# A change to a kernel

A Trainium2 kernel in Tile. Each change is traced through the code before it is run; then its result is given, and at the end why.

## The inputs

From the reference program:

~~~python
D_MODEL = 1024
BATCH = 1
SEQ = 1024
DEPTH = 1
CHUNK = 64
N_MIXERS = 3
PLE_DIM = 256
EPS = 1e-6
MLA_HEADS = 16
MLA_Q_LORA = 384
MLA_KV_LORA = 256
MLA_NOPE = 64
MLA_ROPE = 32
MLA_V = 64
MLA_WIDTH = MLA_HEADS * MLA_V
MLA_IN = MLA_Q_LORA + MLA_KV_LORA + MLA_ROPE + MLA_WIDTH
ROPE_THETA = 10000.0
Q_BLOCK = 128
CONV_WIDTH = 3
CONV_DIM = D_MODEL
CONV_IN = 4 * CONV_DIM
MLSTM_HEADS = 4
MLSTM_INNER = 2 * D_MODEL
MLSTM_DV = MLSTM_INNER // MLSTM_HEADS
MLSTM_DK = MLSTM_DV // 2
MLSTM_IN = 2 * MLSTM_HEADS * MLSTM_DK + 3 * MLSTM_INNER + 2 * MLSTM_HEADS
A_DK = 128
A_DV = 128
A_HEADS = D_MODEL // (2 * A_DV)
CONV_K = 4
B_DK = 128
B_DV = 128
B_HEADS = D_MODEL // (2 * B_DV)
ROPE_BASE = 10000.0
N_GROUPS = 8
EXPERTS_PER_GROUP = 8
N_EXPERTS = N_GROUPS * EXPERTS_PER_GROUP
TOP_K = 2
D_EXPERT = 256
A_QK = A_HEADS * A_DK
A_V = A_HEADS * A_DV
A_CONV = 2 * A_QK + A_V
B_QK = B_HEADS * B_DK
B_V = B_HEADS * B_DV
D_MIX = A_V + B_V
D_IN = sum(IN_SIZES)
def setup_inputs(seed=0):
    out = dict(first_inputs(seed))
    for name, value in second_inputs(seed + 1).items():
        if name != "x":
            out[name + "_2"] = value
    return out
def setup_inputs(seed=0):
    import zlib
    import numpy as np
    out = dict(_drawn_inputs(seed))
    spreads = {}
    factors = {'norm_g': 6.865,
     'mla_q_norm': 8.0,
     'mla_kv_norm': 8.0,
     'norm_a_2': 3.854,
     'norm_b_2': 4.569,
     'ffn_norm_2': 2.705,
     'final_norm_2': 2.879}
    for name, (base, spread) in spreads.items():
        noise = np.random.default_rng([zlib.crc32(name.encode()), seed]).standard_normal(out[name].shape)
        drawn = base * np.exp(spread * noise) if base else spread * noise
        out[name] = jnp.asarray(drawn.astype(out[name].dtype))
    for name, factor in factors.items():
        out[name] = (out[name] * factor).astype(out[name].dtype)
    return out
~~~

## The kernel

This version passes the check below. Parts that the changes do not touch are left out, as marked.

~~~python
import math
from contextlib import ExitStack
import numpy as np
import concourse.bass as bass
import concourse.tile as tile
from concourse import mybir
from concourse._compat import with_exitstack
F32 = mybir.dt.float32
F32R = mybir.dt.float32r
I32 = mybir.dt.int32
F16 = mybir.dt.float16
AF = mybir.ActivationFunctionType
OP = mybir.AluOpType
AX = mybir.AxisListType
T = 1024
D = 1024
NB = 8
EPS = 1e-6
HEADS = 16
SCALE = 96.0 ** -0.5
BIG = 2.0 ** 100
V_NG, V_QN, V_KVN, V_FN, V_AN, V_FFN, V_CONV, V_INVF, V_SGN = 0, 8, 11, 13, 21, 29, 37, 85, 86
V_N = 87
C_ID, C_TRI, C_NEG, C_STRICT, C_N = 0, 1, 2, 3, 4
R_ALOG, R_DT, R_NA, R_NB, R_N = 0, 4, 8, 136, 648
NE = 64
GCAP, SLOTS, ECAP = 192, 192, 64
KEY = 1024.0
TABLES = (("t", 1, F16), ("k", 4, F16), ("w", 3, F32))
CT_G, CT_K, CT_T, CT_I, CT_N = 8, 264, 776, 784, 816
SLOTS_W = "BBBBEEEEAAAABBBBEEEEAAAAWWRFFFF"
def two_pi_parts(n=5, bits=7):
    rest, parts = 2.0 * math.pi, []
    for _ in range(n):
        e = math.floor(math.log2(abs(rest)))
        q = 2.0 ** (e - bits + 1)
        c = math.floor(rest / q) * q
        parts.append(c)
        rest -= c
    return parts
def merge(*threads):
    live = [[0.0, i, g, w] for i, (g, w) in enumerate(threads)]
    while live:
        t = min(live, key=lambda x: (x[0], x[1]))
        try:
            t[0] += next(t[2]) / t[3]
        except StopIteration:
            live.remove(t)
def both(*threads):
    live = [[0.0, i, t[0], t[1]] for i, t in enumerate(threads) if t]
    while live:
        t = min(live, key=lambda x: (x[0], x[1]))
        try:
            n = next(t[2])
            t[0] += n / t[3]
            yield n
        except StopIteration:
            live.remove(t)
def part(g, cost):
    while cost > 0:
        n = next(g)
        cost -= n
        yield n
def paced(g):
    for _ in g:
        yield 1
def lag(g, cost):
    yield cost
    yield from g
class Prog:
    def __init__(self, ctx, tc, a, out, dbg=None):
        self.ctx, self.tc, self.nc, self.a, self.out, self.dbg = ctx, tc, tc.nc, a, out, dbg
        self.cp = ctx.enter_context(tc.tile_pool(name="const", bufs=1))
        self.wp = ctx.enter_context(tc.tile_pool(name="w", bufs=2))
        self.ps = ctx.enter_context(tc.tile_pool(name="ps", bufs=1, space=bass.MemoryType.PSUM))
        self.n, self.nbufs = 0, {}
    def name(self, s):
        self.n += 1
        return f"{s}_{self.n}"
    def blk(self, tag, bufs, dt=F32, shape=(128, 1024), pool=None):
        pool = pool or self.bp
        bufs = self.nbufs.setdefault((id(pool), tag), bufs)
        return pool.tile(list(shape), dt, tag=tag, bufs=bufs, name=self.name(tag))
    def mm(self, shape=(128, 1024)):
        return self.ps.tile(list(shape), F32, tag="mm", bufs=2, name=self.name("mm"))
    def st(self, shape=(128, 512)):
        return self.ps.tile(list(shape), F32, tag="st", bufs=3, name=self.name("st"))
    def op_(self, shape=(128, 512)):
        return self.ps.tile(list(shape), F32, tag="o", bufs=1, name=self.name("o"))
    def split(self, src, hi, lo, gain=None):
        nc = self.nc
        if gain is None:
            nc.scalar.activation(hi, src, AF.Copy)
            nc.vector.tensor_tensor(lo, src, hi.bitcast(F32), op=OP.subtract)
        else:
            nc.scalar.activation(hi, src, AF.Copy, scale=gain)
            nc.vector.scalar_tensor_tensor(lo, src, gain, hi.bitcast(F32), op0=OP.mult, op1=OP.subtract)
    def wload(self, ap, w, eng=None, cuts=None, tiles=None):
        nc = self.nc
        raw = self.wp.tile([128, 1056], F32, tag="wraw", name=self.name("wraw"))
        hi, lo = tiles or [self.wp.tile([128, 1056], F32R, tag=t, name=self.name(t)) for t in ("whi", "wlo")]
# ... lines 102 to 113 left out
    def mm3(self, out, l, r, start, stop):
        t = self.nc.tensor
        t.matmul(out, l[0], r[0], start=start, stop=False)
        t.matmul(out, l[0], r[1], start=False, stop=False)
        t.matmul(out, l[1], r[0], start=False, stop=stop)
    def dense_t(self, w, act, ps=None):
        kt = len(act)
        ps = ps if ps is not None else self.mm()
        for k in range(kt):
            for h in range(2):
                s = slice(h * 512, h * 512 + 512)
                self.mm3(ps[:, s], [x[:, k * 128:(k + 1) * 128] for x in w],
                         [x[:, s] for x in act[k]], k == 0, k == kt - 1)
        return ps
    def add_sq(self, acc, sq):
        if acc:
            self.nc.gpsimd.tensor_tensor(acc[0], acc[0], sq, op=OP.add)
        else:
            acc.append(sq)
    def sum_cols(self, acc):
        nc, x = self.nc, acc[0]
        n = x.shape[1] // 128
        ps = self.st((128, 8))
        for b in range(n):
            nc.tensor.matmul(ps[:, b:b + 1], x[:, b * 128:(b + 1) * 128], self.ones[:, :1], start=True, stop=True)
        cols = self.small((128, n))
        nc.vector.tensor_copy(cols, ps[:, :n])
        return cols
    def small(self, shape, dt=F32, bufs=6):
        return self.cp.tile(list(shape), dt, tag=f"sm{shape[1:]}", bufs=bufs, name=self.name("sm"))
    def rsqrt(self, v, out=None, tmp=None):
        nc = self.nc
        n = v.shape[1]
        y, t = tmp or (self.small((128, n)), self.small((128, n)))
        nc.gpsimd.tensor_tensor(y, v, self.mhalf[:, :n], op=OP.pow)
        nc.vector.tensor_tensor(t, y, y, op=OP.mult)
        nc.vector.scalar_tensor_tensor(t, t, -0.5, v, op0=OP.mult, op1=OP.mult)
        r = out if out is not None else self.small((128, n))
        nc.vector.scalar_tensor_tensor(r, t, 1.5, y, op0=OP.add, op1=OP.mult)
        return r
    def rstd(self, ssq, d):
        v = self.small((128, ssq.shape[1]))
        self.nc.vector.tensor_scalar(v, ssq, 1.0 / d, EPS, op0=OP.mult, op1=OP.add)
        return self.rsqrt(v)
    def row(self, col, out=None):
        nc, n = self.nc, col.shape[1]
        r = out if out is not None else (self.blk("row", 2) if n == 8 else self.h5("row1", 2))
        for h in range(0, n, 4):
            ps = self.st((128, 4, 128))
            for b in range(4):
                nc.tensor.transpose(ps[:, b], col[:, h + b:h + b + 1].to_broadcast([128, 128]), self.ident)
            nc.scalar.activation(r[:, h * 128:(h + 4) * 128].rearrange("p (b t) -> p b t", b=4), ps, AF.Copy)
        return r
    def consts(self):
        nc, a = self.nc, self.a
        self.cst = self.cp.tile([128, C_N * 128], F32, name="cst")
        self.ident = self.cst[:, C_ID * 128:C_ID * 128 + 128]
        self.vec = self.cp.tile([128, V_N], F32, name="vec")
        nc.sync.dma_start(self.vec, a["vec"])
        self.ones = self.cp.tile([128, 128], F32, name="ones")
        nc.vector.memset(self.ones, 1.0)
        self.mhalf = self.cp.tile([128, 64], F32, name="mhalf")
        nc.vector.memset(self.mhalf, -0.5)
    def col(self, v, k=0):
        return self.vec[:, v + k:v + k + 1]
    def rope_tables(self):
# ... lines 180 to 186 left out
        nc.vector.tensor_scalar(ang, ang, self.col(V_INVF), None, op0=OP.mult)
# ... lines 188 to 197 left out
        nc.vector.tensor_scalar(sn, sn, self.col(V_SGN), None, op0=OP.mult)
        self.cosT, self.sinT = cs, sn
    def qk0(self, dt=F32):
        return self.blk("qk0", 8, dt, pool=self.o1)
    def phase1(self):
        nc, a = self.nc, self.a
        self.halfpi = self.cp.tile([128, 1], F32, name="halfpi")
# ... lines 205 to 284 left out
    def dense_k(self, ps, w, act, k):
        for h in range(2):
            s = slice(h * 512, h * 512 + 512)
            self.mm3(ps[h] if isinstance(ps, list) else ps[:, s], [x[:, k * 128:(k + 1) * 128] for x in w],
                     [x[:, s] for x in act[k]], k == 0, k == NB - 1)
# ... lines 290 to 304 left out
    def attention(self):
        nc, a, tc = self.nc, self.a, self.tc
        Q, K = [], []
# ... lines 308 to 323 left out
        V, RQ = {}, {}
# ... lines 325 to 358 left out
        W = {}
        def loads(p):
            if p < 8:
                W["q", p] = self.wload(a["wq"][p], 384)
                W["k", p] = self.wload(a["wk"][p], 256)
# ... lines 364 to 448 left out
            def finish(hf, acc):
                rs = self.st()
                for hh in range(2):
                    nc.tensor.matmul(rs[64 * hh:64 * hh + 64], self.twos, acc[:, hh], start=True, stop=True)
                yield 910
                rc = zs[hf]
                nc.scalar.activation(rc, rs, AF.Copy)
                for r in (slice(0, 256), slice(256, 512)):
                    nc.vector.reciprocal(rc[:, r], rc[:, r])
                nc.gpsimd.tensor_tensor(og[hf], og[hf], rc, op=OP.mult)
                if p < 7:
                    nc.sync.dma_start(self.og_d[p][:, hf * 512:hf * 512 + 512], og[hf])
                else:
                    self.og.setdefault(7, []).append(self.pair((self.A, self.B)[hf](), og[hf]))
                self.dump(f"og{p}_{hf}", og[hf])
# ... lines 464 to 475 left out
        def last():
            if self.pending:
                f, self.pending = self.pending, None
                yield from f
        def main2(p):
            m = main(p)
            for _ in range(6):
                yield next(m)
            yield from last()
            yield from m
        self.pending = None
        self.twos = self.cp.tile([128, 64], F32, name="twos")
        nc.vector.memset(self.twos, 2.0)
        def chain(*g):
            for x in g:
                yield from x
        def prologue():
            next(self.nkv)
            yield 0
            operands(0)
            W["r", 0] = self.wload(a["wr"][0], 384)
            for _ in rope_q(0):
                yield 180
            loads(0)
            yield from prep(0, 1500)
            yield from maxima(0)
# ... lines 502 to 507 left out
        def ahead(p, g):
            loads(p + 1)
            yield from prep(p + 1)
            if g < 4:
                n, w, c = (("v", a["wv"], 512), ("r", a["wr"], 384))[p % 2 == 0]
                W[n, g] = self.wload(w[g], c)
            yield from maxima(p + 1)
            if g < 4:
                yield from (values, rope_q)[p % 2 == 0](g)
# ... lines 517 to 526 left out
    def dump(self, name, ap, shape=None):
        if self.dbg:
            d = self.nc.dram_tensor("dbg_" + name, list(shape or ap.shape), F32, kind="ExternalOutput").ap()
            self.nc.sync.dma_start(d, ap)
    def half(self, tag="t", bufs=1, dt=F32, shape=(128, 4, 128)):
        bufs = self.nbufs.setdefault((id(self.bp), tag), bufs)
        return self.bp.tile(list(shape), dt, tag=tag, bufs=bufs, name=self.name(tag))
    def dram(self, shape, name):
        return self.dp.tile(list(shape), F32, name=name)
    def A(self, dt=F32R, shape=(128, 2, 512)):
        return self.blk("A", 8, dt, shape, pool=self.o2)
    def B(self, dt=F32R, shape=(128, 2, 512)):
        return self.blk("B", 8, dt, shape, pool=self.o2)
    def E(self, dt=F32R, shape=(128, 2, 512)):
        return self.blk("E", 8, dt, shape, pool=self.o3)
    def pair(self, t, src, gain=None):
        self.split(src, t[:, 0], t[:, 1], gain)
        return t
    def dense_h(self, w, act):
        ps = self.st()
        for k, x in enumerate(act):
            self.mm3(ps, [y[:, k * 128:(k + 1) * 128] for y in w], [x[:, 0], x[:, 1]], k == 0, k == len(act) - 1)
        return ps
    def h5(self, tag, bufs=2):
        return self.half(tag, bufs, shape=(128, 512))
    def ple(self):
        nc, a, bp = self.nc, self.a, self.bp
        U = lambda t, b: self.u_(t, b, bp, shape=(128, 512))
        hv = lambda h: slice(h * 512, h * 512 + 512)
        C = lambda: self.blk("C", 8, F32R, (128, 2, 512))
# ... lines 557 to 626 left out
    def ld(self):
        return self.blk("ld", 2, pool=self.p2l)
    def og_pair(self, k):
        t = self.ld()
        self.nc.sync.dma_start(t, self.og_d[k])
        self.og[k] = [self.pair((self.A, self.B)[h](), t[:, h * 512:h * 512 + 512]) for h in range(2)]
    def ple_start(self):
        self.h, self.og = ([], []), {}
        self.rc, self.r2 = (self.o2.tile([128, 8], F32, name=n) for n in ("rc", "r2"))
        self.first = [(self.wload(self.a["wo"][m], 1024), self.mm()) for m in range(2)]
# ... lines 637 to 646 left out
    def ple_third(self):
        ps = [self.st(), self.st()]
        self.first.append((self.w3, ps))
        for k in range(7):
            self.dense_pk(ps, self.w3, self.og, k, 8)
            yield 1300
    def dense_pk(self, ps, w, act, k, n):
        for h in range(2):
            self.mm3(ps[h] if isinstance(ps, list) else ps[:, h * 512:h * 512 + 512],
                     [y[:, k * 128:(k + 1) * 128] for y in w], [act[k][h][:, 0], act[k][h][:, 1]], k == 0, k == n - 1)
    def dense_p(self, w, act):
        ps = self.mm()
        for k in range(len(act)):
            self.dense_pk(ps, w, act, k, len(act))
        return ps
    def keep(self, shape, name, dt=F32):
        return self.bp.tile(list(shape), dt, name="k_" + name)
    def conv_mm(self, m):
        nc, a = self.nc, self.a
        w = self.wload(a["w2"][m], 1024)
        ps = self.cps[m] = self.mm()
        for k in range(8):
            for h in range(2):
                x = self.h[h][k]
                self.mm3(ps[:, h * 512:h * 512 + 512], [y[:, k * 128:(k + 1) * 128] for y in w],
                         [x[:, 0], x[:, 1]], k == 0, k == 7)
            yield 1300
# ... lines 674 to 677 left out
        ps = self.cps.pop(m)
# ... lines 679 to 688 left out
        nc.scalar.activation(th, y, AF.Tanh, scale=0.5)
# ... lines 690 to 707 left out
    def u_(self, tag, bufs, pool, dt=F32, shape=(128, 4, 128)):
        bufs = self.nbufs.setdefault((id(pool), tag), bufs)
        return pool.tile(list(shape), dt, tag=tag, bufs=bufs, name=self.name(tag))
# ... lines 711 to 713 left out
        ps = self.ab
# ... lines 715 to 722 left out
        nc.scalar.activation(t, t, AF.Exp, scale=-1.0)
# ... lines 724 to 760 left out
    def sweep_k(self, ps, w, tb, u, n):
        ts = slice((tb % 4) * 128, (tb % 4) * 128 + 128)
        t = self.nc.tensor
        shared = n == 256
        def go():
            first = None
            for k in range(4):
                x = self.h[tb // 4][4 * u + k]
                for i, (p, q) in enumerate(((0, 0), (0, 1), (1, 0))):
                    m = t.matmul(ps, x[:, p, ts], w[q][:, k * n:k * n + n],
                                 start=u == k == i == 0 and not (shared and tb % 2),
                                 stop=u == 1 and k == 3 and i == 2 and not (shared and tb % 2 == 0))
                    first = first or m
            return first
# ... lines 775 to 779 left out
    def sweep_out(self, i, tb, ps):
        nc = self.nc
        s = self.u_("usw", 2, self.bp, shape=(128, 2, 256))
        for v in range(2):
            nc.scalar.activation(s[:, v], ps[:, v], AF.Copy, scale=self.rc[:, tb + v:tb + v + 1])
        if i >= 6:
            th = self.u_("gth", 1, self.py, shape=(128, 2, 256))
            nc.scalar.activation(th, s, AF.Tanh, scale=0.5)
            nc.vector.scalar_tensor_tensor(s, th, 1.0, s, op0=OP.add, op1=OP.mult)
        nc.sync.dma_start(self.u2_d[i // 2][tb // 2][:, :, (i % 2) * 256:(i % 2) * 256 + 256]
                          .rearrange("b p c -> p b c"), s)
    def u2(self, i, c):
        return self.u2_d[i][c // 2][c % 2].rearrange("p (h d) -> p h d", h=4)
    def bc(self, col):
        return col[:, :, None].to_broadcast([128, 4, 128])
    def bh(self, m):
        return m[:, None, :].to_broadcast([128, 4, 128])
    def cblk(self, i):
        return self.cst[:, i * 128:(i + 1) * 128]
    def qk_scale(self, ssq, f):
        V = self.nc.vector
        v = ssq.rearrange("p c h -> p (c h)")
        V.tensor_scalar(v, v, 1.0, EPS, op0=OP.mult, op1=OP.add)
        self.rsqrt(v, v, [self.u_("qks", 2, self.px, shape=(128, 32)) for _ in range(2)])
        if f != 1.0:
            V.tensor_scalar(v, v, f, None, op0=OP.mult)
    def delta_a(self, c):
        nc, p = self.nc, self.px
        V, A, G, PE = nc.vector, nc.scalar, nc.gpsimd, nc.tensor
        U = lambda t, b: self.u_(t, b, p)
# ... lines 810 to 851 left out
    def diag(self, ap, q):
        s = slice(32 * q, 32 * q + 32)
        return ap.rearrange("c h j i -> (c h) j i")[:, s, s]
    def invert32(self):
        nc, p = self.nc, self.px
        V = nc.vector
        N, X = (self.u_(t, 1, p, shape=(128, 32, 32)) for t in ("y", "invx"))
# ... lines 859 to 874 left out
    def delta_b(self, c):
        nc, p = self.nc, self.py
        V, A, G, PE = nc.vector, nc.scalar, nc.gpsimd, nc.tensor
        U = lambda t, b: self.u_(t, b, p)
# ... lines 879 to 914 left out
    def delta_c(self, c):
        nc, p = self.nc, self.py
        V, A, G, PE = nc.vector, nc.scalar, nc.gpsimd, nc.tensor
        U = lambda t, b: self.u_(t, b, p)
        at, kd, ke, qd, vt, x = self.ch.pop(c)
        r, vn = vt, U("vn", 1)
        S = self.S if c else None
# ... lines 922 to 967 left out
    def retention(self, c):
        nc = self.nc
        V, A, G, PE = nc.vector, nc.scalar, nc.gpsimd, nc.tensor
        U = lambda t, b: self.u_(t, b, self.py)
# ... lines 972 to 989 left out
        _, qf, kk, kf = res
# ... lines 991 to 996 left out
        V.tensor_tensor(at, ap, self.bh(self.cblk(C_TRI)), op=OP.mult)
        yield 930
        RS = self.RS if c else None
# ... lines 1000 to 1018 left out
    def gated(self, i, c):
        nc = self.nc
        U = lambda t, b: self.u_(t, b, self.py)
# ... lines 1022 to 1025 left out
        ps = self.st((128, 4, 128))
# ... lines 1027 to 1066 left out
    def block2(self):
        nc, tc, a = self.nc, self.tc, self.a
        self.mx, self.ch = {}, {}
        self.rep = self.bp.tile([128, R_N], F32, name="rep")
        self.lev = self.bp.tile([128, 2 * 128], F32, name="lev")
        nc.sync.dma_start(self.lev, a["lev"])
        nc.sync.dma_start(self.rep, a["rep"])
        self.gam = self.bp.tile([128, 3, 4], F32, name="gam")
        nc.sync.dma_start(self.gam, a["gam"])
        def chain(*g):
            for x in g:
                yield from x
        self.rn = [self.keep((128, 8, 4), f"rn{i}") for i in range(2)]
        with tc.tile_pool(name="px", bufs=1) as self.px:
# ... lines 1081 to 1085 left out
            def conv(*ms):
                return chain(*[self.conv_tile(m, self.rn[m // 4] if m < 8 else None) for m in ms])
            def rest():
                yield from self.later()
# ... lines 1090 to 1098 left out
        with tc.tile_pool(name="py", bufs=1) as self.py:
            def rule():
                yield from self.delta_b(0)
                for c in range(8):
                    yield from both((self.delta_b(c + 1), 7623) if c < 7 else None, (self.delta_c(c), 3339))
            merge((chain(*[self.sweep(i) for i in range(3, 6)]), 63000), (rule(), 100000))
        with tc.tile_pool(name="pr", bufs=1) as self.py:
# ... lines 1106 to 1112 left out
    def logits(self, lp, h, k, n):
        self.nc.tensor.matmul(lp[0:72], self.wr[:, k], self.x3[k][h], start=n == 0, stop=n == 7)
# ... lines 1115 to 1135 left out
    def half1(self, n):
        if n == 0:
            self.lp1 = self.op_()
        self.logits(self.lp1, 1, 7 - n, n)
        if n in (3, 7):
            yield from self.rows(1, 1 - n // 4, n == 7)
        yield 858
    def half0(self):
        lp = self.st()
        for k in range(8):
            self.logits(lp, 0, k, k)
            yield 858
        yield from self.rows(0, 0)
        yield from self.choose(0, lp)
        yield from self.rows(0, 1)
        yield from self.weights(0)
        self.load_ahead(4)
# ... lines 1153 to 1163 left out
        self.xg = [[x[0], x[3]], [x[1], x[3]], [x[2], x[4]]]
        self.ssq3, self.gr = self.keep((128, 2, 8), "ssq3"), self.keep((128, 8), "gr")
        self.r3 = self.keep((128, 8), "r3")
        self.rhs = {n: self.keep((128, 8, 8, w), "rhs" + n, dt) for n, w, dt in TABLES}
        self.tab = {n: self.keep((128, 2, 8, w), "tab" + n) for n, w, dt in TABLES}
        self.key = self.keep((128, 2, 8, 2), "key")
        self.gidx, self.more = self.keep((128, 2, 8), "gidx", I32), self.keep((128, 2), "more", I32)
        self.total = self.keep((128, 72), "total")
    def router(self):
        G = self.nc.gpsimd
# ... lines 1174 to 1197 left out
    def k8(self, s):
        return self.py.tile([128, 4, 8], F32, tag="k8", bufs=12, name=self.name(s))
    def k1(self):
        return self.py.tile([128, 4], F32, tag="k1", bufs=16, name=self.name("k1"))
    def e64(self):
        return self.u_("e64", 3, self.py, shape=(128, 4, 8, 8))
    def first_max(self, x):
        V = self.nc.vector
        b8 = lambda x: x[:, :, None].to_broadcast([128, 4, 8])
        mx, eq, f, oh = self.k1(), self.k8("eq"), self.k1(), self.k8("oh")
        V.tensor_reduce(mx, x, axis=AX.X, op=OP.max)
        V.tensor_tensor(eq, x, b8(mx), op=OP.is_equal)
        V.tensor_tensor(eq, eq, self.cst8[:, None, :].to_broadcast([128, 4, 8]), op=OP.mult)
        V.tensor_reduce(f, eq, axis=AX.X, op=OP.max)
        V.tensor_tensor(oh, eq, b8(f), op=OP.is_equal)
        return mx, oh, f
    def prefix(self, pre, m, h):
        for c in range(4):
            x = self.nc.vector.tensor_tensor(pre[:, 4 * h + c + 1], pre[:, 4 * h + c], m[:, c], op=OP.add)
        return x.ins
    def ranks(self, pre, m, h):
        PE = self.nc.tensor
        n = pre.shape[2]
        rp = self.st((128, 4, n))
        PE.matmul(rp, self.cblk(C_STRICT), m, start=True, stop=False)
        PE.matmul(rp, self.ones, pre[:, 4 * h:4 * h + 4], start=False, stop=True)
        return rp
    def choose(self, h, lp):
        nc = self.nc
        V, A, G, PE = nc.vector, nc.scalar, nc.gpsimd, nc.tensor
        hs = slice(4 * h, 4 * h + 4)
        lt = self.u_("ld", 2, self.py, shape=(128, 512))
        A.activation(lt[0:72], lp[0:72], AF.Copy)
        yield 2000
        pl = self.st((128, 4, 128))
# ... lines 1233 to 1243 left out
        self.gd = self.k8("gd")
        V.tensor_tensor(self.gd, gl, gm[:, :, None].to_broadcast([128, 4, 8]), op=OP.subtract)
        yield 5000
        rp = self.ranks(self.pg_, og, h)
# ... lines 1248 to 1251 left out
        V.tensor_tensor(t, rp, og, op=OP.mult)
        V.tensor_reduce(gr, t, axis=AX.X, op=OP.add)
# ... lines 1254 to 1256 left out
    def spread(self, n, h, x, eng=None):
        (eng or self.nc.vector).tensor_tensor(
            self.rhs[n][:, 4 * h:4 * h + 4], self.og[:, :, :, None].to_broadcast([128, 4, 8, x.shape[2]]),
            x[:, :, None, :].to_broadcast([128, 4, 8, x.shape[2]]), op=OP.mult)
    def one_hots(self, cs, bufs=1):
        for c in cs:
            a, b = (self.u_(n, bufs, self.py, dt, (128, 256)) for n, dt in (("rk16", F16), ("rk32", F32)))
            self.nc.vector.tensor_scalar(a, self.iotag, self.gr[:, c:c + 1], None, op0=OP.is_equal)
            self.nc.scalar.activation(b, a, AF.Copy)
            yield c, a, b
    def table(self, n, rk, h=0, last=3):
        PE, V = self.nc.tensor, self.nc.vector
        rhs, s = self.rhs[n], self.tab[n]
        w = rhs.shape[3] * 8
        ps = self.st((128, 2, w))
        for j, (c, a, b) in enumerate(rk):
            x, r = a if rhs.dtype == F16 else b, rhs[:, c].rearrange("p g v -> p (g v)")
            first = PE.matmul(ps[:, 0], x[:, 0:128], r, start=j == 0, stop=False)
            with self.tc.issue_after(first.ins):
                PE.matmul(ps[:, 1], x[:, 128:256], r, start=False, stop=j == last)
        s = s.rearrange("p i g v -> p i (g v)")
# ... lines 1278 to 1281 left out
    def index(self):
        V = self.nc.vector
        t, tb = self.u_("ix", 1, self.py, shape=(128, 2, 8)), self.tab["t"][:, :, :, 0]
        V.tensor_scalar(t, tb, 0.0, 4096.0, op0=OP.is_equal, op1=OP.mult)
        V.scalar_tensor_tensor(t, t, -1.0, tb, op0=OP.add, op1=OP.add)
        V.tensor_copy(self.gidx, t)
    def keys(self):
        k = self.tab["k"].rearrange("p i g (c v) -> p i g c v", v=2)
        self.nc.vector.tensor_tensor(self.key, k[:, :, :, :, 0], k[:, :, :, :, 1], op=OP.add)
    def weights(self, h):
        nc = self.nc
        V, A, G, PE = nc.vector, nc.scalar, nc.gpsimd, nc.tensor
        hs = slice(4 * h, 4 * h + 4)
        og, e8, r3 = self.og, self.e8, self.r3[:, hs]
        m1, o1, f1 = self.first_max(e8)
        e9 = self.k8("e9")
# ... lines 1298 to 1300 left out
        V.tensor_tensor(o12, o1, o2, op=OP.add)
# ... lines 1302 to 1309 left out
        rp = self.ranks(self.pe_, me, h)
        with self.tc.issue_after(last):
            self.rsqrt(sq, r3, [self.k1(), self.k1()])
        t, s, d = self.k8("gex"), self.k1(), self.k1()
        V.tensor_tensor(t, self.gd, r3[:, :, None].to_broadcast([128, 4, 8]), op=OP.mult)
        V.tensor_tensor(d, m2, m1, op=OP.subtract)
        V.tensor_tensor(d, d, r3, op=OP.mult)
        A.activation(t, t, AF.Exp)
        A.activation(d, d, AF.Exp)
        yield 1500
        x, rk, vk = self.e64(), self.k8("rk"), self.py.tile([128, 4, 4], F16, tag="vk", bufs=1, name=self.name("vk"))
        V.tensor_tensor(x.rearrange("p c g e -> p c (g e)"), rp, me, op=OP.mult)
        V.tensor_reduce(rk, x.rearrange("p c g e -> p c e g"), axis=AX.X, op=OP.add)
        for i, (o, f) in enumerate(((o1, f1), (o2, f2))):
            u, r = self.k8("u"), self.k1()
            A.activation(vk[:, :, 2 * i], f, AF.Copy, scale=-KEY)
            V.tensor_tensor(u, rk, o, op=OP.mult)
            V.tensor_reduce(r, u, axis=AX.X, op=OP.add)
# ... lines 1328 to 1331 left out
        if h:
            self.keys()
            self.sel = self.match(0, 0, 0)
        w = self.py.tile([128, 4, 3], F32, tag="w12", bufs=1, name=self.name("w12"))
        G.tensor_copy(w[:, :, 2], r3)
        V.tensor_reduce(s, t, axis=AX.X, op=OP.add)
        V.scalar_tensor_tensor(s, d, 1.0, s, op0=OP.add, op1=OP.mult)
# ... lines 1339 to 1343 left out
    def values(self):
        nc = self.nc
        V = nc.vector
        ps = self.st((128, 72))
        nc.tensor.matmul(ps, self.ones, self.total, start=True, stop=True)
        t, n = self.u_("t32", 1, self.py, shape=(128, 32)), self.small((128, 8))
        for i, (s, cap) in enumerate(((slice(64, 72), GCAP), (slice(0, 64), ECAP))):
            k = -(-T // cap)
            V.tensor_reduce(n[:, i:i + 1], ps[:, s], axis=AX.X, op=OP.max)
# ... lines 1353 to 1358 left out
    def slot(self):
        k = SLOTS_W[self.nslot % len(SLOTS_W)]
        self.nslot += 1
        if k == "W":
            return self.wp.tile([128, 1056], F32, tag="wraw", name=self.name("wraw"))[:, 0:1024]
        if k == "R":
            return self.blk("rcrow", 1, pool=self.o2)
        if k == "F":
            return self.blk("F", 4)
        return {"E": self.E, "A": self.A, "B": self.B}[k](F32, (128, 1024))
    def load_ahead(self, n, eng=None):
        for _ in range(n):
            p, j = divmod(len(self.ahead), 12)
            w = self.slot()
            (eng or self.nc.sync).dma_start(w, self.a["wexp"][2 * p + j % 2, j // 2])
            self.ahead.append(w)
    def load(self, p, ahead):
        if not ahead:
            w = []
            for j in range(12):
                w.append(self.slot())
                self.nc.sync.dma_start(w[j], self.a["wexp"][2 * p + j % 2, j // 2])
        else:
            self.load_ahead(max(0, 12 * p + 12 - len(self.ahead)))
            w = self.ahead[12 * p:12 * p + 12]
        return [w[0::2], w[1::2]]
    def parts(self, b):
        return enumerate((slice(0, 128), slice(64, 128) if b == 1 else slice(0, 64)))
    def gather(self, g, b):
        for h, n in self.parts(b):
            self.nc.gpsimd.indirect_dma_start(
                out=self.xg[b][h][n, :], out_offset=None, in_=self.x3_d[:, :],
                in_offset=bass.IndirectOffsetOnAxis(ap=self.gidx[0:n.stop - n.start, h, g:g + 1], axis=0),
                bounds_check=T - 1, oob_is_err=False)
    def match(self, g, b, j):
        V = self.nc.vector
        sel, io = [], self.iotak[:, j * 256:j * 256 + 256]
        for h, n in self.parts(b):
            k = self.key[n, h, g]
            s = self.u_(f"sel{h}", 1, self.bp, F32R, (128, 256))[n]
            V.tensor_scalar(s, io[n], k[:, 0:1], None, op0=OP.is_equal)
            V.scalar_tensor_tensor(s, io[n], k[:, 1:2], s.bitcast(F32), op0=OP.is_equal, op1=OP.add)
            sel.append(s)
        return sel
    def select(self, g, b, j):
        nc = self.nc
        V, A, PE = nc.vector, nc.scalar, nc.tensor
        xT = self.blk("xT", 1, shape=(128, 8, 256), pool=self.py)
        self.xT = xT
        sel = self.sel or self.match(g, b, j)
        self.sel = None
        if j == 0:
            self.hl = []
        for q in range(2):
            if j == 0:
                hi, lo = (self.wp.tile([128, 1056], F32R, tag=t, name=self.name(t)) for t in ("whi", "wlo"))
                self.hl.append((hi, lo))
                for h, n in self.parts(b):
                    r3 = self.tab["w"][n, h, g, 2:3]
                    x, u = self.xg[b][h][n, q * 512:q * 512 + 512], slice(h * 512, h * 512 + 512)
                    A.activation(hi[n, u], x, AF.Copy, scale=r3)
                    self.split_ins = V.scalar_tensor_tensor(lo[n, u], x, r3, hi[n, u].bitcast(F32), op0=OP.mult, op1=OP.subtract)
            for k in range(4):
                ps = self.st((128, 256))
                i = 0
                for h, n in self.parts(b):
                    for y in self.hl[q]:
                        PE.matmul(ps, y[n, h * 512 + k * 128:h * 512 + k * 128 + 128], sel[h],
                                  start=i == 0, stop=i == 3)
                        i += 1
                kk = 4 * q + k
                if k % 2:
                    V.tensor_scalar(xT[:, kk], ps, self.col(V_FFN, kk), None, op0=OP.mult)
                else:
                    A.activation(xT[:, kk], ps, AF.Copy, scale=self.col(V_FFN, kk))
                yield
    def back(self, g, b, p):
        nc = self.nc
        V, G, PE = nc.vector, nc.gpsimd, nc.tensor
        ps = self.op_((128, SLOTS))
        io = self.iotak[:, p * 128:p * 128 + 128]
        for h, n in self.parts(b):
            k, z = self.key[n, h, g], self.tab["w"][n, h, g]
            w, v = (self.u_(f"sw{i}", 2, self.py, shape=(128, 128))[n] for i in range(2))
            V.tensor_scalar(w, io[n], k[:, 0:1], z[:, 0:1], op0=OP.is_equal, op1=OP.mult)
            V.tensor_scalar(v, io[n], k[:, 1:2], z[:, 1:2], op0=OP.is_equal, op1=OP.mult)
            V.tensor_tensor(w, w, v, op=OP.add)
            PE.transpose(ps[:, h * 128:h * 128 + n.stop - n.start], w, self.ident[n, n])
        ws, r = self.small((128, 1)), self.u_("back", 2, self.py, F32R, (128, SLOTS))
        V.tensor_reduce(ws, ps, axis=AX.X, op=OP.add)
        V.tensor_scalar(r, ps, 0.0, None, op0=OP.is_gt)
        return ws, r
    def pairs(self, todo, sources, ahead, hook):
        nc = self.nc
        V, A, G, PE = nc.vector, nc.scalar, nc.gpsimd, nc.tensor
        late = None
        def combine(b, back, y):
            for h, n in self.parts(b):
                ps = self.mm()
                for u in range(2):
                    for i in range(2):
                        PE.matmul(ps[0:n.stop, u * 512:u * 512 + 512], back[:, h * 128 - n.start:h * 128 - n.start + n.stop],
                                  y[i][:, u * 512:u * 512 + 512], start=i == 0, stop=i == 1)
                V.tensor_tensor(self.xg[b][h][n], ps[n], self.xg[b][h][n], op=OP.add)
        first = self.select(*sources[0])
        for n, (g, b, p) in enumerate(todo):
            w = self.load(4 * g + p, ahead)
            gu = self.st()
            for k in range(8):
                if n == 0:
                    next(first)
                for e in range(2):
                    s = 128 * (p % 2) + 64 * e
                    PE.matmul(gu[64 * e:64 * e + 64], self.xT[:, k, s:s + 64],
                              w[e][k // 2][:, (k % 2) * 512:(k % 2) * 512 + 512], start=k == 0, stop=k == 7)
            if n == 0:
                with self.tc.issue_after(self.split_ins.ins):
                    nxt = self.back(*todo[0])
            ws, back = nxt
            t = self.u_("gt", 2, self.py, shape=(128, 256))
            A.activation(t, gu[:, 0:256], AF.Tanh, scale=0.5)
            V.scalar_tensor_tensor(t, t, 1.0, gu[:, 0:256], op0=OP.add, op1=OP.mult)
            V.scalar_tensor_tensor(t, t, ws, gu[:, 256:512], op0=OP.mult, op1=OP.mult)
            if late:
                combine(*late)
            if p % 2 and n + 1 < len(todo):
                merge((paced(self.select(*sources[n + 1])), 1))
            hook(g, p)
            hp = self.op_((128, 2, 128))
            for k in range(2):
                PE.transpose(hp[:, k], t[:, k * 128:(k + 1) * 128], self.ident)
            hT = self.u_("gu", 2, self.py, shape=(128, 2, 128))
            A.activation(hT, hp, AF.Copy, scale=0.5)
            if n + 1 < len(todo):
                nxt = self.back(*todo[n + 1])
            yp = self.mm()
            for u in range(2):
                for k in range(2):
                    for e in range(2):
                        PE.matmul(yp[64 * e:64 * e + 64, u * 512:u * 512 + 512], hT[:, k, 64 * e:64 * e + 64],
                                  w[e][4 + k][:, u * 512:u * 512 + 512], start=k == 0, stop=k == 1)
            y = [self.blk(x, 1, F32R, pool=self.py) for x in ("yh", "yl")]
            A.activation(y[0], yp, AF.Copy)
            V.tensor_tensor(y[1], yp, y[0].bitcast(F32), op=OP.subtract)
            late = b, back, y
        combine(*late)
    def norms(self, b):
        nc = self.nc
        r = []
        for h, n in self.parts(b):
            s, q = self.blk("yh", 1, F32R, pool=self.py), self.u_("f1", 10, self.py, shape=(128, 1))
            nc.scalar.activation(s[n], self.xg[b][h][n], AF.Square, accum_out=q[n])
            v, y = (self.u_("f1", 10, self.py, shape=(128, 1)) for _ in range(2))
            nc.vector.tensor_scalar(v[n], q[n], 1.0 / D, EPS, op0=OP.mult, op1=OP.add)
            nc.gpsimd.tensor_tensor(y[n], v[n], self.mhalf[n, 0:1], op=OP.pow)
            r.append((v, y))
        return r
    def finish(self, g, b, r):
        V = self.nc.vector
        for h, n in self.parts(b):
            x, (v, y) = self.xg[b][h], r[h]
            t, f = (self.u_("f1", 10, self.py, shape=(128, 1)) for _ in range(2))
            V.tensor_tensor(t[n], y[n], y[n], op=OP.mult)
            V.scalar_tensor_tensor(t[n], t[n], -0.5, v[n], op0=OP.mult, op1=OP.mult)
            V.scalar_tensor_tensor(f[n], t[n], 1.5, y[n], op0=OP.add, op1=OP.mult)
            V.scalar_tensor_tensor(x[n], x[n], f[n], self.fn2[n], op0=OP.mult, op1=OP.mult)
            self.nc.gpsimd.indirect_dma_start(
                out=self.out[:, :], out_offset=bass.IndirectOffsetOnAxis(ap=self.gidx[0:n.stop - n.start, h, g:g + 1], axis=0),
                in_=x[n, :], in_offset=None, bounds_check=T - 1, oob_is_err=False)
    def moe(self):
        nc = self.nc
        V = nc.vector
        def hook(g, p):
            if (g, p) == (0, 1):
                self.values()
            if p == 0 and g:
                self.late = self.norms((g - 1) % 3)
            if p == 1 and g:
                self.finish(g - 1, (g - 1) % 3, self.late)
                if g < 6:
                    self.gather(g + 2, (g + 2) % 3)
        todo = [(g, g % 3, p) for g in range(8) for p in range(4)]
        self.pairs(todo, [(g, b, p // 2) for g, b, p in todo], True, hook)
        self.finish(7, 1, self.norms(1))
        rounds = nc.values_load(self.more[0:1, 0:1], min_val=0, max_val=-(-T // GCAP))
        turns = nc.values_load(self.more[0:1, 1:2], min_val=1, max_val=-(-T // ECAP))
        with self.tc.For_i(0, rounds, 1):
            for n, w, dt in TABLES:
                self.table(n, self.one_hots(range(8)), last=7)
# ... lines 1548 to 1550 left out
            for g in range(8):
                self.gather(g, 0)
                self.gather(g, 1)
                with self.tc.For_i(0, turns, 1):
                    self.pairs([(g, 1, p) for p in range(4)], [(g, 0, p // 2) for p in range(4)], False,
                               lambda g, p: None)
                    V.tensor_scalar(self.iotak, self.iotak, float(ECAP), None, op0=OP.add)
                nc.sync.dma_start(self.iotak, self.a["ctab"][:, CT_K:CT_K + 512])
                self.finish(g, 1, self.norms(1))
    def run(self, stop=99):
        nc, tc = self.nc, self.tc
        self.dp = self.ctx.enter_context(tc.tile_pool(name="dram", bufs=1, space=bass.MemoryType.DRAM))
# ... lines 1563 to 1572 left out
        st = {}
        def enter(key, side="left"):
            st[key] = ExitStack()
            return st[key].enter_context(tc.tile_pool(name=key, bufs=1, side=side))
        def cut():
            st["p1"].close()
            self.bp = enter("att")
        def cut2():
            st["o1"].close()
            self.o2, self.p2l = enter("o2", "right"), enter("p2l", "right")
        self.cut, self.cut2 = cut, cut2
        self.o1, self.bp = enter("o1", "right"), enter("p1")
        self.x = []
        self.phase1()
# ... lines 1587 to 1589 left out
        with tc.tile_pool(name="p2a", bufs=1) as self.bp:
            self.ple()
        st["p2l"].close()
        if stop > 3:
            with tc.tile_pool(name="p2b", bufs=1) as self.bp:
                if stop > 3:
                    self.block2()
            with tc.tile_pool(name="p2c", bufs=1) as self.bp:
                self.setup()
                if stop > 4:
                    with tc.tile_pool(name="p2r", bufs=1) as self.py:
                        self.wr = self.blk("wrt", 1, shape=(128, 8, 72), pool=self.py)
                        nc.sync.dma_start(self.wr, self.a["wrt"])
                        for k in range(8):
                            nc.vector.tensor_scalar(self.wr[:, k], self.wr[:, k], self.col(V_FFN, k), None, op0=OP.mult)
                        self.router()
                if stop > 5:
                    with tc.tile_pool(name="p2m", bufs=1) as self.py:
# ... lines 1608 to 1610 left out
def pack(inp):
    f = lambda n: np.asarray(inp[n])
    r = {}
    r["xT"] = np.ascontiguousarray(f("x")[0].T).reshape(8, 128, T)
    r["positions"] = np.ascontiguousarray(f("positions"))
    def tiles(w, cols):
        k = w.shape[0] // 128
        return np.ascontiguousarray(w[:, cols].reshape(k, 128, len(cols)).transpose(1, 0, 2).reshape(128, -1))
    ar = np.arange
    w1 = f("mla_w_in")[0]
# ... lines 1621 to 1632 left out
    for v, n, k in ((V_NG, "norm_g", 8), (V_QN, "mla_q_norm", 3), (V_KVN, "mla_kv_norm", 2), (V_FN, "final_norm", 8),
                    (V_AN, "attn_norm_2", 8), (V_FFN, "ffn_norm_2", 8)):
        vec[:, v:v + k] = f(n).reshape(k, 128).T
    vec[:, V_CONV:V_CONV + 48] = f("conv_a_2")[0].reshape(4, 12, 128).transpose(2, 1, 0).reshape(128, 48)
# ... lines 1637 to 1642 left out
    for b in (32, 64):
        lev.append(((i // (2 * b) == j // (2 * b)) & (i // b % 2 == 0) & (j // b % 2 == 1)) * 1.0)
    r["cst"] = np.concatenate([(j == i) * 1.0, (j <= i) * 1.0, np.where(j <= i, 0.0, -BIG), (j < i) * 1.0],
                              1).astype(np.float32)
# ... lines 1647 to 1664 left out
    r["wrt"] = np.ascontiguousarray(np.concatenate([f("w_router_group_2")[0], f("w_router_expert_2")[0]], 1)
                                    .reshape(8, 128, 72).transpose(1, 0, 2))
    gu = np.concatenate([f("w_gate_2")[0], f("w_up_2")[0]], 2).reshape(NE, 4, 2, 128, 512).transpose(0, 1, 3, 2, 4)
    dn = f("w_down_2")[0].reshape(NE, 2, 128, 1024)
    r["wexp"] = np.concatenate([gu.reshape(NE, 4, 128, 1024), dn], 1)
    rep = np.concatenate([f("a_log_2")[0], f("dt_bias_2")[0], f("norm_a_2")[0], f("norm_b_2")[0]])
    r["rep"] = np.ascontiguousarray(np.broadcast_to(rep, (128, R_N)))
# ... lines 1672 to 1691 left out
@with_exitstack
def kernel_body(ctx: ExitStack, tc: tile.TileContext, ins, out: bass.AP):
    Prog(ctx, tc, ins, out).run()
def kernel(**inputs):
    import concourse.bacc as _bacc
    from concourse.bass_utils import run_bass_kernel_spmd as _run
    nc = _bacc.Bacc("TRN2", target_bir_lowering=False, num_devices=1)
    arrays = {f"in_{k}_dram": v for k, v in pack(inputs).items()}
    ins = {k[3:-5]: nc.dram_tensor(k, v.shape, mybir.dt.from_np(v.dtype), kind="ExternalInput").ap()
           for k, v in arrays.items()}
    out = nc.dram_tensor("out_0_dram", (T, D), F32, kind="ExternalOutput").ap()
    with tile.TileContext(nc) as tc:
        kernel_body(tc, ins, out)
    r = _run(nc, [arrays], core_ids=[0])
    return r.results[0]["out_0_dram"].reshape(1, T, D)
~~~

## The check

Each version is built for the chip and then run in the instruction-level simulator with its race detector on. The run must end, and the outputs must be finite and agree with the reference within bounds. A version can fail by a data race, a semaphore race, a deadlock, NaN or inf, wrong values, a read of memory that it has not written, or a refusal by the build. The simulator fills memory that was never written with NaN and refuses most reads of bytes that still belong to an earlier tile. Tile gives a tile its slot at its first write; tiles of one tag take their slots in the order in which the code first writes them, while other ready work may be reordered; a deadlock over slots is found when the kernel is built. The race detector takes semaphore waits and drains, with what follows from them, as order. Queue order serves between TensorE's matmuls and transposes, except in the row-tile case below; on another engine it does not order a compute instruction's write after an earlier compute instruction's read, whatever the distance. It also counts as data races, when nothing orders them, two engines on one PSUM bank and 32-partition quadrant, reads included; two matmuls from different row tiles of one tiling mode into one bank and quadrant; and two Pool instructions in which different Q7 cores both read or both write the same 16 partitions, the cores being counted from each operand's start partition. A wait on an engine's compute instruction covers its earlier compute instructions. Most reads of SBUF or PSUM bytes last written under another tensor's name are refused, padding included.

## Change 1, to the kernel above

~~~diff
--- before.py
+++ after.py
@@ -1393,18 +1393,18 @@
     def match(self, g, b, j):
         V = self.nc.vector
         sel, io = [], self.iotak[:, j * 256:j * 256 + 256]
-        for h, n in self.parts(b):
-            k = self.key[n, h, g]
-            s = self.u_(f"sel{h}", 1, self.bp, F32R, (128, 256))[n]
-            V.tensor_scalar(s, io[n], k[:, 0:1], None, op0=OP.is_equal)
-            V.scalar_tensor_tensor(s, io[n], k[:, 1:2], s.bitcast(F32), op0=OP.is_equal, op1=OP.add)
+        for h in range(2):
+            k = self.key[:, h, g]
+            s = self.u_(f"sel{h}", 1, self.bp, F32R, (128, 256))
+            V.tensor_scalar(s, io, k[:, 0:1], None, op0=OP.is_equal)
+            V.scalar_tensor_tensor(s, io, k[:, 1:2], s.bitcast(F32), op0=OP.is_equal, op1=OP.add)
             sel.append(s)
         return sel
     def select(self, g, b, j):
         nc = self.nc
         V, A, PE = nc.vector, nc.scalar, nc.tensor
-        xT = self.blk("xT", 1, shape=(128, 8, 256), pool=self.py)
-        self.xT = xT
+        xT = self.blk("xT", 2, shape=(128, 8, 256), pool=self.py)
+        self.xTs.append(xT)
         sel = self.sel or self.match(g, b, j)
         self.sel = None
         if j == 0:
@@ -1416,21 +1416,30 @@
                 for h, n in self.parts(b):
                     r3 = self.tab["w"][n, h, g, 2:3]
                     x, u = self.xg[b][h][n, q * 512:q * 512 + 512], slice(h * 512, h * 512 + 512)
+                    y = lo[n, u] if h == 0 else hi[64 - n.start:128 - n.start, u]
                     A.activation(hi[n, u], x, AF.Copy, scale=r3)
-                    self.split_ins = V.scalar_tensor_tensor(lo[n, u], x, r3, hi[n, u].bitcast(F32), op0=OP.mult, op1=OP.subtract)
-            for k in range(4):
-                ps = self.st((128, 256))
-                i = 0
-                for h, n in self.parts(b):
-                    for y in self.hl[q]:
-                        PE.matmul(ps, y[n, h * 512 + k * 128:h * 512 + k * 128 + 128], sel[h],
-                                  start=i == 0, stop=i == 3)
-                        i += 1
-                kk = 4 * q + k
-                if k % 2:
-                    V.tensor_scalar(xT[:, kk], ps, self.col(V_FFN, kk), None, op0=OP.mult)
-                else:
-                    A.activation(xT[:, kk], ps, AF.Copy, scale=self.col(V_FFN, kk))
+                    self.split_ins = V.scalar_tensor_tensor(y, x, r3, hi[n, u].bitcast(F32), op0=OP.mult, op1=OP.subtract)
+            for k0 in range(0, 4, 2):
+                ps = self.st((128, 2, 256))
+                first = None
+                def go(v):
+                    hi, lo = self.hl[q]
+                    for i, (y, o, m) in enumerate(((hi, 0, sel[0]), (lo, 0, sel[0]), (hi, 512, sel[1]))):
+                        c = o + (k0 + v) * 128
+                        r = PE.matmul(ps[:, v], y[:, c:c + 128], m, start=v == i == 0, stop=v == 1 and i == 2)
+                        yield r
+                first = next(g0 := go(0))
+                for _ in g0:
+                    pass
+                with self.tc.issue_after(first.ins):
+                    for _ in go(1):
+                        pass
+                for v in range(2):
+                    kk = 4 * q + k0 + v
+                    if v:
+                        V.tensor_scalar(xT[:, kk], ps[:, v], self.col(V_FFN, kk), None, op0=OP.mult)
+                    else:
+                        A.activation(xT[:, kk], ps[:, v], AF.Copy, scale=self.col(V_FFN, kk))
                 yield
     def back(self, g, b, p):
         nc = self.nc
@@ -1452,28 +1461,40 @@
         nc = self.nc
         V, A, G, PE = nc.vector, nc.scalar, nc.gpsimd, nc.tensor
         late = None
+        self.xTs = []
         def combine(b, back, y):
             for h, n in self.parts(b):
-                ps = self.mm()
-                for u in range(2):
-                    for i in range(2):
-                        PE.matmul(ps[0:n.stop, u * 512:u * 512 + 512], back[:, h * 128 - n.start:h * 128 - n.start + n.stop],
-                                  y[i][:, u * 512:u * 512 + 512], start=i == 0, stop=i == 1)
-                V.tensor_tensor(self.xg[b][h][n], ps[n], self.xg[b][h][n], op=OP.add)
-        first = self.select(*sources[0])
+                ps, x = self.mm(), self.xg[b][h]
+                o = slice(64 - n.start, 128 - n.start)
+                ns = (n, n) if h == 0 else (n, o)
+                bk = back[:, h * 128:h * 128 + n.stop - n.start]
+                for i in range(2):
+                    for u in range(2):
+                        PE.matmul(ps[ns[u], u * 512:u * 512 + 512], bk, y[i][:, u * 512:u * 512 + 512],
+                                  start=i == 0, stop=i == 1)
+                if h == 0:
+                    V.tensor_tensor(x[n], ps[n], x[n], op=OP.add)
+                else:
+                    for u in range(2):
+                        c = slice(u * 512, u * 512 + 512)
+                        V.tensor_tensor(x[n, c], ps[ns[u], c], x[n, c], op=OP.add)
+        ahead_of = self.select(*sources[0])
         for n, (g, b, p) in enumerate(todo):
             w = self.load(4 * g + p, ahead)
             gu = self.st()
+            if n == 0:
+                for _ in ahead_of:
+                    pass
+                ahead_of = None
+            if p % 2 == 0:
+                xT = self.xTs.pop(0)
             for k in range(8):
-                if n == 0:
-                    next(first)
                 for e in range(2):
                     s = 128 * (p % 2) + 64 * e
-                    PE.matmul(gu[64 * e:64 * e + 64], self.xT[:, k, s:s + 64],
+                    PE.matmul(gu[64 * e:64 * e + 64], xT[:, k, s:s + 64],
                               w[e][k // 2][:, (k % 2) * 512:(k % 2) * 512 + 512], start=k == 0, stop=k == 7)
             if n == 0:
-                with self.tc.issue_after(self.split_ins.ins):
-                    nxt = self.back(*todo[0])
+                nxt = self.back(*todo[0])
             ws, back = nxt
             t = self.u_("gt", 2, self.py, shape=(128, 256))
             A.activation(t, gu[:, 0:256], AF.Tanh, scale=0.5)
@@ -1481,22 +1502,27 @@
             V.scalar_tensor_tensor(t, t, ws, gu[:, 256:512], op0=OP.mult, op1=OP.mult)
             if late:
                 combine(*late)
-            if p % 2 and n + 1 < len(todo):
-                merge((paced(self.select(*sources[n + 1])), 1))
+            if p % 2 == 0 and n + 2 < len(todo):
+                ahead_of = self.select(*sources[n + 2])
             hook(g, p)
+            sel = ahead_of if n + 2 < len(todo) or p % 2 else None
+            if sel:
+                next(sel, None)
             hp = self.op_((128, 2, 128))
             for k in range(2):
                 PE.transpose(hp[:, k], t[:, k * 128:(k + 1) * 128], self.ident)
             hT = self.u_("gu", 2, self.py, shape=(128, 2, 128))
             A.activation(hT, hp, AF.Copy, scale=0.5)
-            if n + 1 < len(todo):
-                nxt = self.back(*todo[n + 1])
+            if sel:
+                next(sel, None)
             yp = self.mm()
             for u in range(2):
                 for k in range(2):
                     for e in range(2):
                         PE.matmul(yp[64 * e:64 * e + 64, u * 512:u * 512 + 512], hT[:, k, 64 * e:64 * e + 64],
                                   w[e][4 + k][:, u * 512:u * 512 + 512], start=k == 0, stop=k == 1)
+            if n + 1 < len(todo):
+                nxt = self.back(*todo[n + 1])
             y = [self.blk(x, 1, F32R, pool=self.py) for x in ("yh", "yl")]
             A.activation(y[0], yp, AF.Copy)
             V.tensor_tensor(y[1], yp, y[0].bitcast(F32), op=OP.subtract)
@@ -1538,7 +1564,8 @@
                 if g < 6:
                     self.gather(g + 2, (g + 2) % 3)
         todo = [(g, g % 3, p) for g in range(8) for p in range(4)]
-        self.pairs(todo, [(g, b, p // 2) for g, b, p in todo], True, hook)
+        with self.tc.manual_schedule(engines={mybir.EngineType.PE}):
+            self.pairs(todo, [(g, b, p // 2) for g, b, p in todo], True, hook)
         self.finish(7, 1, self.norms(1))
         rounds = nc.values_load(self.more[0:1, 0:1], min_val=0, max_val=-(-T // GCAP))
         turns = nc.values_load(self.more[0:1, 1:2], min_val=1, max_val=-(-T // ECAP))
~~~

### Trace

1. The hunks, in order.
 - `match`: `sel0`/`sel1` (tags in `self.bp`, 1 buffer each) and `key[:, h, g]` go to all 128 partitions.
 - `select` head: tag `xT` goes from 1 to 2 buffers of `(128, 8, 256)`; the tiles queue in `self.xTs`.
 - `select` body: lo of the short part goes into the free half of `hi`. One `st` bank holds two 256-column groups under one `start`, with six matmuls in place of eight and a yield per two blocks.
 - `pairs`/`combine`: the short part is multiplied with 64 stationary columns and writes `ps[ns[u]]`. Vector adds once per `u`.
 - `pairs`, first pair: the generator is drained and `xT` popped. The `issue_after` around `back` goes.
 - `pairs`, body: `select` for `n + 2` is drawn with two `next` calls per pair, and `back` follows the `yp` matmuls.
 - `moe`: `manual_schedule` on PE around the main `pairs`.

2. `match`. Are rows 64..127 of `key[:, 1, g]` written, and with what? `table` fills both indices over all partitions (its evacuation is partly left out). The earlier code read `key[64:128, 1, g]` when b = 1 and `key[0:64, 1, g]` otherwise, while `gather` takes `gidx[0:64, 1]` in both cases. Correct results for both b need rows 64..127 to repeat the slots of rows 0..63. `one_hots` has no dependence on b, so this holds for every g.

3. Short part, b = 0: n = 0:64. hi goes to `hi[0:64, 512:1024]` and lo to `hi[64:128, 512:1024]`. For b = 1, n = 64:128 and lo goes to `hi[0:64, 512:1024]`. All 128 rows of these columns are written under the name of `hi`. The matmul `(hi, 512, sel[1])` sums hi rows and lo rows against equal selector rows, giving hi + lo. The Vector inputs `x` and `hi[n, u]` both start at n.start, so they share a quadrant. `lo[:, 512:]` is not written and is no longer read. This closes.

4. Bank sharing in `select`. `(128, 2, 256)` fp32 is 2048 bytes, one bank. Only v = 0, i = 0 has `start`. By the Trainium skill's PSUM page this clears the bits of the whole bank for the written quadrants, so v = 1 must come later. `with self.tc.issue_after(first.ins)` orders it, and its first matmul finds clear bits and overwrites. The final `stop` changes nothing on the chip. Closed.

5. Generator counts. `select` yields 2 × 2 = 4 times, each after its evacuations.
 - n = 0: source 0 is drained, `xTs` has one tile and it is popped. `ahead_of` becomes source 2, and two `next` calls follow.
 - n = 1: two more `next` calls complete it.
 - n = 2 pops that tile and starts source 4.
 - n = 28 starts source 30, n = 29 ends it, n = 30 pops it with `sel` None, and n = 31 draws on an exhausted generator with default None.
 - The four-pair call: source 2 starts at n = 0 and ends at n = 1; n = 2 gives None.
 Counts agree.

6. Lifetimes. Is `self.hl` replaced while j = 1 needs it? Source 2 (j = 1) is finished at n = 1, and source 4 (j = 0) resets the list at n = 2. `whi`/`wlo` have two buffers, and their earlier readers precede the new first writes. Source 4 reads `xg` of g = 1, gathered before; groups 3 to 7 were gathered at p = 1 of the group two before. It is read before the group's own `combine`. `x[3]` is shared by disjoint halves. Closed.

7. Slots and PE order. `o` (1 buffer): `hp`, then `back`'s bank after `hT` is copied, then the next `hp`; each is read before the next first write. `st`: `gu` is first written after the drained select, and its three readers precede the next `select`. `yh`/`yl`: `late` is combined before they are rewritten. Tag `back` (2) holds n and n + 1. PE in program order meets no later holder. The implementation of `manual_schedule` is not shown.

8. `combine`, h = 1. For b = 0 the outputs are `ps[0:64, 0:512]` and `ps[64:128, 512:1024]`; for b = 1 they are `ps[64:128, 0:512]` and `ps[0:64, 512:1024]`. Both are written before Vector reads them, in separate banks, and the other input is in SBUF. Values are right. Is the operand legal? `back` and `y` are F32R, and the output now starts at partition 64 with 64 columns. The old code for b = 1 took `back[:, 64:192]` into `ps[0:128]` and read only the upper half, so no F32R output began at 64. The printed matmuls into `[64 * e:...]` (`gu`, `yp`, `rs`) all have F32 operands. The Trainium skill's PSUM page says float32r matmuls force col_grp to 0xf, all column groups, which does not fit a column tile at 64. It names no build refusal, so this is a strong suspicion of an illegal operand, not a certainty.

9. Space. `xT` adds 8192 bytes per partition. Is there room? Live in the main stage, in bytes per partition:
 - const: cst 2048, vec 352, ones 512, mhalf 256, twos 256, halfpi 32, small tags at least 384: 3840.
 - w: three tags × 2 × 4224 = 25344.
 - o2: A 32768, B 32768, rcrow 4096, rc and r2 64: 69696.
 - o3: E 32768.
 - p2c: F 16384; five x tiles (full 1024-column rows) 20480; printed `keep` tiles 2560; sel 2048; iotak and iotag 3072; fn2 4096: 48640.
 - p2m: xT 16384; yh and yl 8192; gt 2048; gu 2048; sw0 and sw1 2048; back 1536; f1 320; rk16 and rk32 1536; t32 128: 34240.
 Sum: 214528.

10. The Trainium skill's SBUF page leaves about 208 KiB, 212992 bytes, after the DMA scratch. The total is 1536 above it; the old one, 206336, fits by 6656. Could a term be absent? The slot string uses exactly 8 A, 8 B, 8 E, 2 W, 1 R and 4 F, so the x tiles need their own bytes. `finish` multiplies by a full-width `fn2`. `iotak` is 512 columns, filled from `ctab` by a sync DMA, which cannot cast. `setup` is left out, so the dtype and pool of `fn2` and the x tiles are inferred from their uses. Anything further hidden only raises the sum.

11. Removed order. `issue_after(self.split_ins.ins)` around the first `back` only shaped Vector order; the data edges through `key` and `tab` remain. The bank of `back` is guarded by its tag. No race follows.

12. Weighing. Dataflow, counts, accumulation flags and lifetimes hold. Two faults point to the build. The second `xT` buffer takes the countable bytes past the usable partition, which any schedule would meet. The F32R outputs at partition 64 take a column placement the old code had avoided. The first rests on a total partly inferred from uses, the second on a rule not stated as a refusal. The forecast is a refusal by the build, most likely for lack of space or for that matmul operand.

Verdict before the run: the build refuses it (chance of passing: 33 in 100).

### Result

The version was refused by the build.

~~~text
ValueError: Not enough space for pool "p2m" with 33.5 kb per partition, max_allocated=0 in MemoryType.SB. There was 30.03125 kb per partition left
  Pool allocated at kernel.py:1634
  line 1731, in kernel: kernel_body(tc, ins, out)
~~~

## Trying a fix

Steps 9 and 10 already found the lack of space. The message's 33.5 kb for "p2m" is 34304 bytes: step 9's 34240 plus 64 for "ix" in `index`. Only 30.03125 kb, 30752 bytes, was left, so 3552 must go. Three half tiles of "xT" in place of two whole ones free 4096.

~~~diff
--- before.py
+++ after.py
@@ -1404,5 +1404,5 @@
         nc = self.nc
         V, A, PE = nc.vector, nc.scalar, nc.tensor
-        xT = self.blk("xT", 2, shape=(128, 8, 256), pool=self.py)
+        xT = [self.blk("xT", 3, shape=(128, 4, 256), pool=self.py) for _ in range(2)]
         self.xTs.append(xT)
         sel = self.sel or self.match(g, b, j)
@@ -1438,7 +1438,7 @@
                     kk = 4 * q + k0 + v
                     if v:
-                        V.tensor_scalar(xT[:, kk], ps[:, v], self.col(V_FFN, kk), None, op0=OP.mult)
+                        V.tensor_scalar(xT[q][:, k0 + v], ps[:, v], self.col(V_FFN, kk), None, op0=OP.mult)
                     else:
-                        A.activation(xT[:, kk], ps[:, v], AF.Copy, scale=self.col(V_FFN, kk))
+                        A.activation(xT[q][:, k0 + v], ps[:, v], AF.Copy, scale=self.col(V_FFN, kk))
                 yield
     def back(self, g, b, p):
@@ -1492,5 +1492,5 @@
                 for e in range(2):
                     s = 128 * (p % 2) + 64 * e
-                    PE.matmul(gu[64 * e:64 * e + 64], xT[:, k, s:s + 64],
+                    PE.matmul(gu[64 * e:64 * e + 64], xT[k // 4][:, k % 4, s:s + 64],
                               w[e][k // 2][:, (k % 2) * 512:(k % 2) * 512 + 512], start=k == 0, stop=k == 7)
             if n == 0:
~~~

"p2m" falls to 30208 bytes, leaving 544. The even pair writes the next source's first half into the third slot. The odd pair's `gu` matmuls finish the old source before the second half takes its first slot, so three slots suffice without a circular wait. The count of yields is unchanged. The main risk is a fault hidden behind the space refusal: step 8's F32R outputs at partition 64, or the order of PE under `manual_schedule`. Chance of passing: 57 in 100.

The patched version was refused by the build.

~~~text
DOES NOT COMPILE: (Matmult: I-12813)Source Kernel "kernel:"File "kernel.py",line 1473 [INTERNAL_ERROR] [NCC_IXCG864] ISA check failed
 6# 0x0000562B8B56459B in bin/walrus_driver
[cut]
~~~

### A second try, on top of the first

The first try cured the space refusal; a fault hidden behind it shows. The refusal is now an ISA check on a Matmult, NCC_IXCG864, at line 1473; the trace printed after it is cut. Counted from the third hunk's new start, 1461, line 1473 is the `PE.matmul` in `combine`. Its operands `bk` and `y[i]` are F32R, and for h = 1 the change's `ns` puts 64 output rows at partition 64: u = 1 where b is 0 or 2, u = 0 where b = 1. The old code wrote `ps[0:n.stop]`, always from partition 0, including 64 columns at `ps[0:64]`. Step 8 suspected this. A repair must start every F32R output at partition 0. Writing `ps[m]` with m = 0:64 keeps the change's 64 stationary columns; Vector can read it into `x[n]`. The other printed matmuls with an output at partition 64 have F32 operands.

~~~diff
--- before.py
+++ after.py
@@ -1466,17 +1466,11 @@
             for h, n in self.parts(b):
                 ps, x = self.mm(), self.xg[b][h]
-                o = slice(64 - n.start, 128 - n.start)
-                ns = (n, n) if h == 0 else (n, o)
+                m = slice(0, n.stop - n.start)
                 bk = back[:, h * 128:h * 128 + n.stop - n.start]
                 for i in range(2):
                     for u in range(2):
-                        PE.matmul(ps[ns[u], u * 512:u * 512 + 512], bk, y[i][:, u * 512:u * 512 + 512],
+                        PE.matmul(ps[m, u * 512:u * 512 + 512], bk, y[i][:, u * 512:u * 512 + 512],
                                   start=i == 0, stop=i == 1)
-                if h == 0:
-                    V.tensor_tensor(x[n], ps[n], x[n], op=OP.add)
-                else:
-                    for u in range(2):
-                        c = slice(u * 512, u * 512 + 512)
-                        V.tensor_tensor(x[n, c], ps[ns[u], c], x[n, c], op=OP.add)
+                V.tensor_tensor(x[n], ps[m], x[n], op=OP.add)
         ahead_of = self.select(*sources[0])
         for n, (g, b, p) in enumerate(todo):
~~~

Every F32R output in `combine` now begins at partition 0, with 128 or 64 columns, both of which the old code used. The two `u` groups keep separate banks and their own `start`. For b = 1 Vector adds `ps[0:64]` to `x[64:128]`, a pairing the change already traced for u = 1, with only one SBUF tensor input. Space and tile counts stay. What remains is a fault that only the simulator shows, in the shifted lo half or the PE order. Chance of passing: 77 in 100.

The patched version passed the check.

The run confirms that the three half tiles of "xT" fit beside "p2m"'s other tags and that F32R outputs from partition 0 pass the build. It also shows that `ps[0:64]` may be added to `x[64:128]`. The patched version was not run on a chip. Together the two patches cure both faults. They add no explicit ordering, though with three half tiles the second half of a source has to wait until the odd pair's `gu` matmuls have finished with the slot it takes. They give up the second column placement, which put the short part's two `u` halves on different partitions; its 64 stationary columns and the earlier select stay.

## Why change 1 failed

Two rules decide the case. A pool must fit in the space that the open pools leave, as the build's allocator requires. Before the change the single whole `xT` tile kept "p2m" at 26112 bytes, which left 4640 to spare. The second buffer was the only growth in the pool.

The second rule is that a float32r matmul may not write its output from partition 64. The Trainium skill's PSUM page gives the ground: such a matmul forces col_grp to 0xf, all column groups, which does not fit a column tile that starts at 64. The build's message names no operand, so this reading rests on the line and on the pass once the outputs began at partition 0. Before the change `ps[0:n.stop]` protected these lines. For b = 1 it spent 128 stationary columns, and Vector read the upper half.

On a chip. The build refuses this version, so no program exists and nothing reaches a chip.

The trace in hindsight. The forecast of a refusal was right, and both of its suspicions came true. Steps 9 and 10 decided the first refusal by adding up bytes, and step 8 foresaw the second.

Step 9 is false: "Sum: 214528" is low. Its p2m figure, 34240, omits tag `ix` (2 × 8 × 4 = 64 bytes). Its other pools sum to 180288; with a limit of about 208 KiB, the first message implies about 182,100.

Step 10 is false: "The total is 1536 above it" should be 3552, and "fits by 6656" should be 4640.

Steps 9 and 10 inferred the x tiles and `fn2` from their uses, since `setup` is left out, and step 2 leaned on the partly omitted `table`. The runs settle that the space was short, and the pass bears out the values on the inputs of the check. Step 8 called the F32R output at partition 64 a strong suspicion and not a certainty; the second message settles it as a refusal.

To carry over. When a change adds a buffer to a large tag in a nearly full SBUF, add up the pool's tags in bytes per partition, small ones included, and compare with what the pools open at that point leave. When a change moves a matmul's output to another start partition, check the operand dtype too: a float32r output has to start where all column groups fit. A first refusal can hide a second one.
